# A change to a kernel

A Trainium2 kernel in Tile. Each change is traced through the code before it is run; then its result is given, and at the end why.

## The inputs

From the reference program:

~~~python
D_MODEL = 1024
BATCH = 1
SEQ = 512
DEPTH = 1
D_CONV = D_MODEL // 2
CONV_WIDTH = 31
GROUP_DIM = 64
N_HEADS = 8
N_KV_HEADS = 2
HEAD_DIM = 64
D_ATTN = N_HEADS * HEAD_DIM
D_KV = N_KV_HEADS * HEAD_DIM
WINDOW = 128
BLOCK = 128
D_IN = 2 * D_CONV + D_ATTN + 2 * D_KV
N_GROUPS = 4
EXPERTS_PER_GROUP = 8
N_EXPERTS = N_GROUPS * EXPERTS_PER_GROUP
TOP_K = 2
D_EXPERT = D_MODEL // 4
ALPHA = (2.0 * DEPTH) ** 0.25
BETA = (8.0 * DEPTH) ** -0.25
EPS = 1e-5
NEG_INF = -1e30
kernel_name = "hymba_conformer_swa_sink_hmoe_deepnorm_adaln"
_drawn_inputs = setup_inputs
def setup_inputs(seed: int = 0) -> dict:
    key = jax.random.key(seed)
    ks = jax.random.split(key, 32)
    L, D = DEPTH, D_MODEL
    nrm = lambda k, shp, s: jax.random.normal(k, shp, jnp.float32) * s
    col_scale = jnp.concatenate([
        jnp.full((2 * D_CONV,), BETA), jnp.ones((D_ATTN + D_KV,)), jnp.full((D_KV,), BETA)])
    return {
        "x": nrm(ks[0], (BATCH, SEQ, D), 1.0),
        "c": nrm(ks[1], (BATCH, D), 1.0),
        "w_ada": nrm(ks[2], (L, D, 6 * D), 0.5 * D ** -0.5),
        "b_ada": nrm(ks[3], (L, 6 * D), 0.02),
        "w_in": nrm(ks[4], (L, D, D_IN), D ** -0.5) * col_scale,
        "b_in": nrm(ks[5], (L, D_IN), 0.02),
        "conv_w": nrm(ks[6], (L, CONV_WIDTH, D_CONV), CONV_WIDTH ** -0.5),
        "conv_b": nrm(ks[7], (L, D_CONV), 0.02),
        "conv_ln_g": 1.0 + nrm(ks[8], (L, D_CONV), 0.02),
        "conv_ln_b": nrm(ks[9], (L, D_CONV), 0.02),
        "conv_out_g": 1.0 + nrm(ks[10], (L, D_CONV), 0.02),
        "sinks": nrm(ks[11], (L, N_HEADS), 0.5),
        "attn_out_g": 1.0 + nrm(ks[12], (L, D_ATTN), 0.02),
        "w_out": nrm(ks[13], (L, D_CONV + D_ATTN, D), (D_CONV + D_ATTN) ** -0.5 * BETA),
        "b_out": nrm(ks[14], (L, D), 0.02),
        "ln1_g": 1.0 + nrm(ks[15], (L, D), 0.02),
        "ln1_b": nrm(ks[16], (L, D), 0.02),
        "w_router_group": nrm(ks[17], (L, D, N_GROUPS), D ** -0.5),
        "b_router_group": nrm(ks[18], (L, N_GROUPS), 0.01),
        "w_router_expert": nrm(ks[19], (L, D, N_EXPERTS), D ** -0.5),
        "b_router_expert": nrm(ks[20], (L, N_EXPERTS), 0.01),
        "w_gate": nrm(ks[21], (L, N_EXPERTS, D, D_EXPERT), D ** -0.5 * BETA),
        "w_up": nrm(ks[22], (L, N_EXPERTS, D, D_EXPERT), D ** -0.5 * BETA),
        "w_down": nrm(ks[23], (L, N_EXPERTS, D_EXPERT, D), D_EXPERT ** -0.5 * BETA),
        "ln2_g": 1.0 + nrm(ks[24], (L, D), 0.02),
        "ln2_b": nrm(ks[25], (L, D), 0.02),
    }
def setup_inputs(seed=0):
    import zlib
    import numpy as np
    out = dict(_drawn_inputs(seed))
    spreads = {}
    factors = {'b_ada': 4.806,
     'b_in': 5.545,
     'conv_b': 7.882,
     'conv_ln_g': 8.0,
     'conv_ln_b': 8.0,
     'conv_out_g': 8.0,
     'sinks': 8.0,
     'attn_out_g': 8.0,
     'b_out': 8.0,
     'ln1_g': 2.848,
     'ln1_b': 2.85,
     'w_router_group': 4.556,
     'b_router_group': 8.0,
     'w_router_expert': 4.519,
     'b_router_expert': 8.0,
     'w_gate': 4.15,
     'w_up': 3.991,
     'w_down': 4.012,
     'ln2_g': 2.859,
     'ln2_b': 2.806}
    for name, (base, spread) in spreads.items():
        noise = np.random.default_rng([zlib.crc32(name.encode()), seed]).standard_normal(out[name].shape)
        drawn = base * np.exp(spread * noise) if base else spread * noise
        out[name] = __import__('jax').numpy.asarray(drawn.astype(out[name].dtype))
    for name, factor in factors.items():
        out[name] = (out[name] * factor).astype(out[name].dtype)
    return out
~~~

## The kernel

This version passes the check below. Parts that the changes do not touch are left out, as marked.

~~~python
from contextlib import ExitStack
import concourse.bass as bass
import concourse.tile as tile
from concourse import mybir
from concourse.masks import make_identity
from concourse._compat import with_exitstack
F32 = mybir.dt.float32
F32R = mybir.dt.float32r
BF = mybir.dt.bfloat16
I32 = mybir.dt.int32
U32 = mybir.dt.uint32
AF = mybir.ActivationFunctionType
ALU = mybir.AluOpType
ET = mybir.EngineType
AX = mybir.AxisListType
P = 128
SEQ = 512
D = 1024
NB = 4
KD = 8
NE = 32
FE = 256
DC = 512
TAPS = 31
ALPHA = 2.0 ** 0.25
EPS = 1e-5
BIGN = -1e30
NOSLOT = 4096.0
@with_exitstack
def hymba_block(ctx, tc, x, c, w_ada, b_ada, w_in, b_in, conv_w, conv_b, conv_ln_g, conv_ln_b,
# ... lines 31 to 37 left out
    def pool(name, bufs=1, **kw):
        return ctx.enter_context(tc.tile_pool(name=name, bufs=bufs, **kw))
# ... lines 40 to 44 left out
    ps = ps1.enter_context(tc.tile_pool(name="ps", bufs=1, space=bass.MemoryType.PSUM))
    mid = ExitStack()
    pm_ = mid.enter_context(tc.tile_pool(name="mid", bufs=1))
    p1 = ExitStack()
    ph = p1.enter_context(tc.tile_pool(name="ph", bufs=1, side="right"))
    pc1 = p1.enter_context(tc.tile_pool(name="cst1", bufs=1, side="right"))
    inp = ExitStack()
    pi = inp.enter_context(tc.tile_pool(name="inp", bufs=1, side="right"))
    def psA(name):
        return ps.tile([P, 512], F32, tag="A", name=name, bufs=4)
    def psB(name):
        return ps.tile([P, 512], F32, tag="B", name=name, bufs=2)
    def pstp(name):
        return ps.tile([P, 512], F32, tag="tp", name=name, bufs=2)
    def w4(name, dt=F32):
        return pr.tile([P, D], dt, tag="w4", name=name, bufs=4)
    def k2(name, dt=F32):
        return ph.tile([P, 512], dt, tag="k2", name=name, bufs=3)
    def bcast(ap, n):
        return bass.AP(tensor=ap.tensor, offset=ap.offset, ap=[[0, n]] + [list(a) for a in ap.ap])
    V, S, T, G = nc.vector, nc.scalar, nc.tensor, nc.gpsimd
    class Ring:
        def __init__(self, pl, n):
            self.pl, self.n, self.todo, self.out, self.end = pl, n, [], 0, 0
        def push(self, key, load):
            self.todo.append((key, load))
            self.pump()
        def pump(self):
            while self.todo and self.out < self.end + self.n:
                key, load = self.todo.pop(0)
                ck[key] = self.pl.tile([P, 2048], F32, tag="ck", name="ck_" + "_".join(map(str, key)))
                load(ck[key])
                self.out += 1
        def done(self, n=1):
            self.end += n
            self.pump()
    ck = {}
    RW, RS = Ring(ringW, NRW), Ring(ringS, NRS)
# ... lines 83 to 85 left out
    xacc = cst.tile([P, NB, D], F32, name="xacc")
# ... lines 87 to 93 left out
    small_loads = []
    def later_load(dst, src):
        small_loads.append((dst, src))
    def some(n):
        for _ in range(min(n, len(small_loads))):
            nc.sync.dma_start(*small_loads.pop(0))
    def stage_rows(key, src, n):
        r = nrow[0]
        rows[key] = r
        nrow[0] += n
        later_load(stg[r:r + n, :], src)
# ... lines 105 to 110 left out
    for key, src in (("bq", b_in[0, 1024:1536]), ("ag", attn_out_g[0])):
# ... lines 112 to 117 left out
    bm = pi.tile([P, 2, 512], F32, name="bm")
# ... lines 119 to 121 left out
    sinkb = pc1.tile([P, 8], F32, name="sinkb")
    later_load(sinkb, bcast(sinks[0], P))
    brb = pc1.tile([P, 40], F32, name="brb")
# ... lines 125 to 127 left out
    wr = pc1.tile([P, KD, 40], F32, name="wr")
# ... lines 129 to 131 left out
    l1g = cst.tile([P, KD], F32, name="l1g")
    later_load(l1g, ln1_g[0].rearrange("(p k) -> p k", k=KD))
    l1b = cst.tile([P, KD], F32, name="l1b")
    later_load(l1b, ln1_b[0].rearrange("(p k) -> p k", k=KD))
    def load_ada0(a, i):
        def go(t):
            src = w_ada[2 * i * P:2 * (i + 1) * P, 0:2048].rearrange("(kk p) (v h n) -> p kk v h n", kk=2, v=2, h=2)
            tv = t.rearrange("p (kk v n) -> p kk v n", kk=2, v=2)
            for kk in range(2):
                nc.sync.dma_start(tv[:, kk], src[:, kk, :, a, :])
        return go
    def load_in(c0, c1=None):
        def go(t):
            tv = t.rearrange("p (k c) -> p k c", k=KD)
            if c1 is None:
                nc.sync.dma_start(tv, w_in[:, c0:c0 + 256].rearrange("(k p) c -> p k c", p=P))
            else:
                for s, c_ in enumerate((c0, c1)):
                    nc.sync.dma_start(tv[:, :, s * P:(s + 1) * P], w_in[:, c_:c_ + P].rearrange("(k p) c -> p k c", p=P))
        return go
    def load_ada(s, k):
        return lambda t: nc.sync.dma_start(t, w_ada[k * P:(k + 1) * P, s * 2048:(s + 1) * 2048])
# ... lines 154 to 171 left out
    ident = cst.tile([P, P], F32, name="ident")
    make_identity(nc, ident)
    identb = pc1.tile([P, P], BF, name="identb")
    G.tensor_copy(identb, ident)
    sel = pc1.tile([P, 2], F32, name="sel")
    V.tensor_add(sel, ident[:, 0:64:32], ident[:, 64:128:32])
    bd = pc1.tile([P, P], F32, name="bd")
# ... lines 179 to 181 left out
    on512 = pc1.tile([P, P], F32, name="on512")
    V.memset(on512, 1.0 / DC)
    onesb = cst.tile([P, P], BF, name="onesb")
    V.memset(onesb, 1.0)
    triu = cst.tile([P, P], BF, name="triu")
    G.affine_select(out=triu, in_=onesb, pattern=[[1, P]], compare_op=ALU.is_gt, fill=0.0,
                    base=0, channel_multiplier=-1)
    maskf = k2("maskf")[:, 0:256]
    V.memset(maskf, 0.0)
    G.affine_select(out=maskf[:, 0:128], in_=maskf[:, 0:128], pattern=[[1, P]],
                    compare_op=ALU.is_gt, fill=BIGN, base=0, channel_multiplier=-1)
    G.affine_select(out=maskf[:, 128:256], in_=maskf[:, 128:256], pattern=[[-1, P]],
                    compare_op=ALU.is_ge, fill=BIGN, base=0, channel_multiplier=1)
    maskb = pc1.tile([P, 256], BF, name="maskb")
    G.tensor_copy(maskb, maskf)
    iota1 = cst.tile([P, 512], F32, name="iota1")
    G.iota(iota1, pattern=[[1, 512]], base=1, channel_multiplier=0, allow_small_or_imprecise_dtypes=True)
    iota0 = cst.tile([P, 32], F32, name="iota0")
    G.iota(iota0, pattern=[[1, 32]], base=0, channel_multiplier=0, allow_small_or_imprecise_dtypes=True)
    epst = cst.tile([P, 1], F32, name="epst")
    V.memset(epst, EPS)
    mhalf = cst.tile([P, 1], F32, name="mhalf")
    V.memset(mhalf, -0.5)
    s4 = cst.tile([P, NB, 2, 4], F32, name="s4")
# ... lines 206 to 210 left out
    colc = pc1.tile([P, 24], F32, name="colc")
    V.tensor_copy(colc, tp[:, 0:24])
    sil = pc1.tile([P, KD], F32, name="sil")
    S.activation(sil, colc[:, 0:KD], AF.Silu)
    crep = pc1.tile([P, KD, 32], F32, name="crep")
    V.tensor_copy(crep, sil[:, :, None].to_broadcast([P, KD, 32]))
    bsc1 = pc1.tile([P, KD], F32, name="bsc1")
    V.tensor_scalar(bsc1, colc[:, 16:24], 1.0, None, op0=ALU.add)
    col = pc1.tile([P, 64], F32, name="col")
    cw = pc1.tile([P, NB, 32], F32, name="cw")
    def C(key, i=0, n=1):
        r = rows[key] + i
        return col[:, r:r + n]
    def columns():
        tp = pstp("tp_stg")
        T.transpose(tp[:, 0:64], stg, ident[0:64, 0:64])
        V.tensor_copy(col, tp[:, 0:64])
        tp = pstp("tp_cw")
        for g in range(4):
            T.transpose(tp[:, g * 32:g * 32 + TAPS], cws[:, g * P:(g + 1) * P], ident[:TAPS, :TAPS])
        V.tensor_copy(cw[:, :, 0:TAPS], tp[:, :P].rearrange("p (g t) -> p g t", t=32)[:, :, 0:TAPS])
    xT = ph.tile([P, KD, SEQ], F32, tag="b16", name="xT", bufs=1)
    def x_t(k):
        tp = pstp("tp_x")
        for b in range(NB):
            T.transpose(tp[:, b * P:(b + 1) * P], xacc[:, b, k * P:(k + 1) * P], ident)
        (V.tensor_copy if k % 2 else S.copy)(xT[:, k, :], tp)
    def ada0(acc, a, i):
        t = ck["a0", a, i].rearrange("p (kk v n) -> p kk v n", kk=2, v=2)
        for kk in range(2):
            for v in range(2):
                j = 2 * kk + v
                T.matmul(acc[j * 32:(j + 1) * 32, :], crep[:, 2 * i + kk, :], t[:, kk, v, :], start=i == 0,
                         stop=i == 3, tile_position=(0, j * 32))
        RS.done()
    sh1 = pc1.tile([P, KD], F32, name="sh1")
    sc1 = pc1.tile([P, KD], F32, name="sc1")
    def finish0(acc, a):
        ms = k2("ms0")
        V.tensor_copy(ms, acc)
        pc = pstp("pc0")[:, 0:8]
        for q in range(4):
            T.matmul(pc[:, 2 * q:2 * q + 2], ms[:, q * P:(q + 1) * P], sel, start=True, stop=True)
        pv = pc.rearrange("p (q v) -> p v q", v=2)
        ks = slice(4 * a, 4 * a + 4)
        V.tensor_add(sc1[:, ks], pv[:, 1, :], bsc1[:, ks])
        V.tensor_add(sh1[:, ks], pv[:, 0, :], colc[:, 8 + 4 * a:12 + 4 * a])
    hh = pi.tile([P, KD, SEQ], F32R, name="hh")
    hl = pi.tile([P, KD, SEQ], F32R, name="hl")
    def h_hi(k):
        S.activation(hh[:, k, :], xT[:, k, :], AF.Identity, bias=sh1[:, k:k + 1], scale=sc1[:, k:k + 1])
    def h_lo(k):
        V.tensor_scalar(xT[:, k, :], xT[:, k, :], sc1[:, k:k + 1], sh1[:, k:k + 1], op0=ALU.mult, op1=ALU.add)
        V.tensor_sub(hl[:, k, :], xT[:, k, :], hh[:, k, :].bitcast(F32))
    vp = pm_.tile([P, 4, 30 + SEQ], F32, name="vp")
    V.memset(vp[:, :, 0:30], 0.0)
    kT = pm_.tile([P, SEQ], F32, name="kT")
    vt = pm_.tile([P, NB, P], F32, name="vt")
    units = []
    def src_u(g, half):
        return lambda: [ck["u", g].rearrange("p (k c) -> p k c", k=KD)[:, :, half * P:(half + 1) * P]]
    def src_q(j):
        return lambda: [ck["q", s].rearrange("p (k c) -> p k c", k=KD)[:, :, j * 64:(j + 1) * 64] for s in range(2)]
    def src_kv(half):
        return lambda: [ck["kv",].rearrange("p (k c) -> p k c", k=KD)[:, :, half * P:(half + 1) * P]]
    def split(u, a):
        srcs = units[u][1]()
        hi, lo = [pi.tile([P, 512], F32R, tag="w2", name=n, bufs=8).rearrange("p (k c) -> p k c", k=4)
                  for n in ("whi", "wlo")]
        w = P // len(srcs)
        for i, src in enumerate(srcs):
            cs = slice(i * w, (i + 1) * w)
            S.activation(hi[:, :, cs], src[:, 4 * a:4 * a + 4, :], AF.Copy)
            V.tensor_sub(lo[:, :, cs], src[:, 4 * a:4 * a + 4, :], hi[:, :, cs].bitcast(F32))
        return hi, lo
    def mm(acc, w, a):
        hi, lo = w
        for i, (l, r) in enumerate(((hi, hh), (lo, hh), (hi, hl))):
            for k in range(4):
                T.matmul(acc, l[:, k, :], r[:, 4 * a + k, :], start=a == 0 and i == 0 and k == 0,
                         stop=a == 1 and i == 2 and k == 3)
    vtaps, ptaps = [], []
    def conv_groups(gs):
        yps = {}
        def v(g, j):
            if j == 0:
                V.tensor_scalar(y[:, g, :], vp[:, g, 0:SEQ], cw[:, g, 0:1], C("cb", g), op0=ALU.mult, op1=ALU.add)
            else:
                V.scalar_tensor_tensor(y[:, g, :], vp[:, g, j:j + SEQ], cw[:, g, j:j + 1], y[:, g, :],
                                       op0=ALU.mult, op1=ALU.add)
        def p(g, j):
            if j == 1:
                yps[g] = pm_.tile([P, SEQ], F32, tag="yp", name="yp", bufs=2)
                S.activation(yps[g], vp[:, g, j:j + SEQ], AF.Copy, scale=cw[:, g, j:j + 1])
                return
            t = pm_.tile([P, SEQ], F32, tag="yt", name="yt", bufs=2)
            S.activation(t, vp[:, g, j:j + SEQ], AF.Copy, scale=cw[:, g, j:j + 1])
            G.tensor_tensor(yps[g], yps[g], t, op=ALU.add)
        def m(g):
            G.tensor_tensor(y[:, g, :], y[:, g, :], yps[g], op=ALU.add)
# ... lines 311 to 314 left out
    def fill(nv, np_):
        for lst, n in ((vtaps, nv), (ptaps, np_)):
            for _ in range(min(n, len(lst))):
                lst.pop(0)()
    held = {}
    def post_ua(g, acc):
        held[g] = acc
    def post_ub(g, acc):
        sg = pm_.tile([P, 512], F32, tag="sg", name="sg", bufs=2)
        S.activation(sg, acc, AF.Sigmoid, bias=C("bu", 4 + g))
        V.scalar_tensor_tensor(vp[:, g, 30:], held[g], C("bu", g), sg, op0=ALU.add, op1=ALU.mult)
        if g % 2:
            conv_groups((g - 1, g))
        RW.done()
    def post_q(j, acc):
        S.activation(qT[:, j, :], acc, AF.Identity, bias=C("bq", j))
        if j == 3:
            RW.done(2)
    def post_k(acc):
        S.activation(kT, acc, AF.Identity, bias=C("bkv", 0))
    def post_v(acc):
        vT = pm_.tile([P, 512], F32, tag="sg", name="vT", bufs=2)
        S.activation(vT, acc, AF.Identity, bias=C("bkv", 1))
        tp = pstp("tp_v")
        for b in range(NB):
            T.transpose(tp[:, b * P:(b + 1) * P], vT[:, b * P:(b + 1) * P], ident)
        V.tensor_copy(vt.rearrange("p b c -> p (b c)"), tp)
        RW.done()
# ... lines 343 to 349 left out
    modd = dram.tile([2, 4, 512], F32, name="modd")
    flat = modd.rearrange("s j n -> s (j n)")
# ... lines 352 to 367 left out
    def step(n):
        for _ in range(n):
            next(lat, None)
# ... lines 371 to 400 left out
    y = ph.tile([P, KD, SEQ], F32, tag="b16", name="y", bufs=1)
# ... lines 402 to 419 left out
    sh2 = cst.tile([P, KD], F32, name="sh2")
    sc2 = cst.tile([P, KD], F32, name="sc2")
# ... lines 422 to 425 left out
    pa_ = att.enter_context(tc.tile_pool(name="att", bufs=1, side="right", reuse_waits="tile"))
    def load_wo(o):
        def go(t):
            tv = t.rearrange("p (k c) -> p k c", k=2)
            if o < 2:
                nc.sync.dma_start(tv, w_out[o * 256:(o + 1) * 256, :].rearrange("(k p) c -> p k c", p=P))
            else:
                wv = w_out[512:1024, :].rearrange("(s j c) n -> s c j n", s=2, j=4)
                for s in range(2):
                    nc.sync.dma_start(tv[s * 64:(s + 1) * 64], wv[s][:, 2 * (o - 2):2 * (o - 1), :])
        return go
# ... lines 437 to 440 left out
    def exp_table():
        i = S.preload_act_table_set("natural_log_exp_and_others")
        tc.keep_in_program_order(i)
        tc.issue_after(i)
    def rstd(pm, nm):
        rt = pa_.tile([P, 512], F32, tag="t2", name=nm, bufs=4)
        S.activation(rt, pm, AF.Ln, bias=epst)
        S.activation(rt, rt, AF.Exp, scale=-0.5)
        return rt
    sinkj = pc1.tile([P, 8], F32, name="sinkj")
# ... lines 451 to 468 left out
    def soft(b):
        k0 = 0 if b else 1
        sp = st_[b]
        ex = pa_.tile([P, 4, 2, 256], F32, tag="ex", name="ex", bufs=2)
        nm = pa_.tile([P, 8], F32, tag="nm", name="nm", bufs=2)
        es = pa_.tile([P, 8], F32, tag="es", name="es", bufs=2)
        rs = pa_.tile([P, 8], F32, tag="rs", name="rs", bufs=2)
# ... lines 476 to 497 left out
    def values(b):
# ... lines 499 to 501 left out
        for kt in range(k0, 2):
            for s in range(2):
# ... lines 504 to 506 left out
                pT = pa_.tile([P, 512], F32, tag="pT", name="pT", bufs=4)
# ... lines 508 to 514 left out
        sq = pa_.tile([P, 512], F32, tag="t2", name="sqa", bufs=4)
        S.activation(sq, po, AF.Square)
        st_[b] = po, sq
    def att_rms(b):
        po, sq = st_[b]
        pm = pstp("pm")
        T.matmul(pm, bd, sq, start=True, stop=True)
        rt = rstd(pm, "rta")
        for j in range(4):
            js = slice(j * P, (j + 1) * P)
            V.scalar_tensor_tensor(yA[:, j, b * P:(b + 1) * P], po[:, js], C("ag", j), rt[:, js],
                                   op0=ALU.mult, op1=ALU.mult)
    def conv_mean():
        pm = pstp("lnm")
        for g in range(4):
            T.matmul(pm, on512, y[:, g, :], start=g == 0, stop=g == 3)
        for g in range(4):
            V.tensor_sub(y[:, g, :], y[:, g, :], pm)
            S.activation(vp[:, g, 0:512], y[:, g, :], AF.Square)
    def conv_norm():
        pv = pstp("lnv")
        for g in range(4):
            T.matmul(pv, on512, vp[:, g, 0:512], start=g == 0, stop=g == 3)
        rc = rstd(pv, "rc")
        for g in range(4):
            V.tensor_mul(y[:, g, :], y[:, g, :], rc)
    def conv_silu():
        for g in range(4):
            i = S.activation(y[:, g, :], y[:, g, :], AF.Silu, bias=C("cbb", g), scale=C("cg", g))
            tc.keep_in_program_order(i)
            if g == 0:
                tc.issue_after(i)
        exp_table()
        for g in range(4):
            S.activation(vp[:, g, 0:512], y[:, g, :], AF.Square)
    def conv_rms():
        pms = []
        for g in range(4):
            pms.append(psA("rm"))
            T.matmul(pms[g], bd, vp[:, g, 0:512], start=True, stop=True)
        for g in range(4):
            rt = rstd(pms[g], "rtr")
            V.scalar_tensor_tensor(y[:, g, :], y[:, g, :], C("cog", g), rt, op0=ALU.mult, op1=ALU.mult)
# ... lines 558 to 580 left out
    if "yc" in dbg:
        nc.sync.dma_start(dbg["yc"], y)
    mid.close()
    att.close()
    ringB = pool("ringB", NRB, reuse_waits="tile")
    rws = ExitStack()
    pr = rws.enter_context(tc.tile_pool(name="rows", bufs=1, side="right", reuse_waits="tile"))
    row = {}
    for nm_, src in (("g1", flat[0, 0:1024]), ("bo", b_out[0]), ("lg", ln1_g[0]), ("lb", ln1_b[0])):
        row[nm_] = pr.tile([P, D], F32, name="r" + nm_)
        nc.sync.dma_start(row[nm_], bcast(src, P))
    G.tensor_tensor(row["bo"], row["bo"], row["g1"], op=ALU.mult)
    for b in range(NB):
        V.scalar_tensor_tensor(xacc[:, b, :], xacc[:, b, :], ALPHA, row["bo"], op0=ALU.mult, op1=ALU.add)
    G.tensor_scalar(row["lg"], row["lg"], ALPHA, None, op0=ALU.mult)
    G.tensor_scalar(row["lb"], row["lb"], ALPHA, None, op0=ALU.mult)
    seq = [ringW] * NRW + [ringS] * (NRS - 4) + [ringB] * NRB + [ringS] * 4
    NR = len(seq)
    nck = [0]
    W = {}
    def echunk(name, dt=F32):
        t = seq[nck[0] % NR].tile([P, 2048], dt, tag="ck", name=name)
        nck[0] += 1
        return t
    def load_gu(e, a):
        t = echunk(f"gu{e}_{a}").rearrange("p (m k f) -> p m k f", m=2, k=4)
        for m, w in enumerate((w_gate, w_up)):
            nc.sync.dma_start(t[:, m], w[e].rearrange("(p k) f -> p k f", k=KD)[:, 4 * a:4 * a + 4, :])
        W[e, a] = t
    def load_dn(e):
        t = echunk(f"dn{e}").rearrange("p (k n) -> p k n", k=2)
        nc.sync.dma_start(t, w_down[e].rearrange("(k p) n -> p k n", p=P))
        W[e, 2] = t
    loads = []
    for q in range(8):
        es = [8 * j + q for j in range(4)]
        for e in es:
            loads += [lambda e=e, a=a: load_gu(e, a) for a in range(2)] + [lambda e=e: load_dn(e)]
    def emit_loads(upto):
        while loads and nck[0] < upto:
            loads.pop(0)()
    emit_loads(NR - 4)
    xhd = dram.tile([SEQ, D], F32, name="xhd")
# ... lines 624 to 629 left out
    Gc = cst.tile([P, KD], F32, name="Gc")
    Bc = cst.tile([P, KD], F32, name="Bc")
    Aall = cst.tile([P, NB, 32], BF, name="Aall")
    def router_weights():
        tc.keep_in_program_order(V.tensor_scalar(sc2, sc2, 1.0, None, op0=ALU.add))
        V.tensor_mul(Gc, l1g, sc2)
        V.tensor_mul(Bc, l1b, sc2)
        V.tensor_add(Bc, Bc, sh2)
        Bb = w4("Bb").rearrange("p (k t) -> p k t", k=KD)
        V.tensor_copy(Bb, Bc[:, :, None].to_broadcast([P, KD, P]))
        pl = pstp("tp_rb")
        for k in range(KD):
            T.matmul(pl[:, 0:40], Bb[:, k, :], wr[:, k, :], start=k == 0, stop=k == KD - 1)
        V.tensor_add(brb, brb, pl[:, 0:40])
        V.tensor_mul(wr, wr, Gc[:, :, None].to_broadcast([P, KD, 40]))
    def small(nm, n, dt=F32):
        return pr.tile([P, n], dt, tag=f"s_{nm}{n}", name=nm, bufs=2 if nm in ("mv", "ve", "rst", "nmr", "st") else 1)
    sx = {}
    def oproj(b, hf):
        t = xacc[:, b, :]
        if hf == 0:
            sx[b, "st"] = small("st", 12)
        st = sx[b, "st"]
        fs = slice(hf * 512, (hf + 1) * 512)
# ... lines 654 to 657 left out
        V.tensor_mul(tm, po, row["g1"][:, fs])
        V.tensor_add(t[:, fs], t[:, fs], tm)
        V.bn_stats(st[:, hf * 6:(hf + 1) * 6], t[:, fs])
    def norm1(b):
        t = xacc[:, b, :]
        mv = small("mv", 2)
        V.bn_aggr(mv, sx[b, "st"])
        ve = small("ve", 1)
        V.tensor_scalar(ve, mv[:, 1:2], EPS, None, op0=ALU.add)
        rst = small("rst", 1)
        G.tensor_tensor(rst, ve, mhalf, op=ALU.pow)
        nmr = small("nmr", 1)
        V.scalar_tensor_tensor(nmr, mv[:, 0:1], -1.0, rst, op0=ALU.mult, op1=ALU.mult)
        xh = w4("xh")
        xhv = xh.rearrange("t (k p) -> t p k", p=P)
        tv = t.rearrange("t (p k) -> t p k", k=KD)
        h = P if b < NB - 1 else P // 2
        S.activation(xhv[:, 0:h], tv[:, 0:h], AF.Identity, bias=nmr, scale=rst)
        if h < P:
            V.tensor_scalar(xhv[:, h:], tv[:, h:], rst, nmr, op0=ALU.mult, op1=ALU.add)
        nc.sync.dma_start(xhd[b * P:(b + 1) * P, :], xh)
        G.tensor_tensor(tv, xhv, row["lg"].rearrange("t (p k) -> t p k", k=KD), op=ALU.mult)
        G.tensor_tensor(t, t, row["lb"], op=ALU.add)
        sx[b, "xh"] = xh
    def logits(b, pl):
        xh = sx[b, "xh"]
        xhT = w4("xhT").rearrange("p (k t) -> p k t", k=KD)
        for hf in range(2):
            tp = pstp("tp_h")
            for q in range(4):
                T.transpose(tp[:, q * P:(q + 1) * P], xh[:, (4 * hf + q) * P:(4 * hf + q + 1) * P], ident)
            (V.tensor_copy if hf else S.copy)(xhT[:, 4 * hf:4 * hf + 4, :].rearrange("p k t -> p (k t)"), tp)
        for k in range(KD):
            T.matmul(pl, xhT[:, k, :], wr[:, k, :], start=k == 0, stop=k == KD - 1)
    def route(bs, pl, back):
        n = len(bs)
        b0 = bs[0]
        lg = small("lg", 40 * n).rearrange("p (b c) -> p b c", b=n)
        V.tensor_add(lg, pl, brb[:, None, :].to_broadcast([P, n, 40]))
        g8 = small("g8", 8 * n).rearrange("p (b c) -> p b c", b=n)
        gi = small("gi", 8 * n, U32).rearrange("p (b c) -> p b c", b=n)
# ... lines 699 to 720 left out
        E = small("E", 64 * n).rearrange("p (c e) -> p c e", e=32)
# ... lines 722 to 736 left out
        es = small("es", n)
# ... lines 738 to 749 left out
        V.tensor_scalar(rk, rk, 1.0, None, op0=ALU.add)
        for i, b in enumerate(bs):
            L = pr.tile([P, 2, 4, 32], F32R, tag="L", name="L", bufs=2)
# ... lines 753 to 756 left out
            for k in range(2):
                R = k2("R", F32R)
# ... lines 759 to 768 left out
    def nothing():
        pass
# ... lines 771 to 782 left out
    NS = 8 + 4 * 32
    tk = cst.tile([P, NS], F32, name="tk")
    gt = cst.tile([P, NS], F32, name="gt")
    tk2 = cst.tile([P, 32], F32, name="tk2")
    gt2 = cst.tile([P, 32], F32, name="gt2")
    ixa = cst.tile([P, NS], F32, name="ixa")
    idx = cst.tile([P, NS], I32, name="idx")
    def index(c0, c1):
        V.tensor_scalar(ixa[:, c0:c1], tk[:, c0:c1], 0.0, NOSLOT, op0=ALU.is_equal, op1=ALU.mult)
        V.scalar_tensor_tensor(idx[:, c0:c1], tk[:, c0:c1], -1.0, ixa[:, c0:c1], op0=ALU.add, op1=ALU.add)
# ... lines 793 to 795 left out
    p1.close()
    mo = pool("mo", side="right", reuse_waits="tile")
    xgb, xgx = [], []
    for lst, n in ((xgb, 1), (xgx, NX + 1)):
        for i in range(n):
            t = mo.tile([P, D], F32, name=f"xg{n}_{i}")
            G.memset(t, 0.0)
            lst.append(t)
    def gather(slot, t, r=P):
        G.indirect_dma_start(out=t[0:r], out_offset=None, in_=xhd,
                             in_offset=bass.IndirectOffsetOnAxis(ap=idx[0:r, slot:slot + 1], axis=0),
                             bounds_check=SEQ - 1, oob_is_err=False)
# ... lines 808 to 810 left out
    cnt = cst.tile([P, 32], I32, name="cnt")
    V.tensor_copy(cnt, pcn)
    tmp = mo.tile([P, 4, 512], F32, name="gs")
# ... lines 814 to 830 left out
    V.tensor_copy(tmp[:, 3, :], psx)
    xsl = tmp[:, 3, :].rearrange("p (j a e) -> p j a e", j=4, a=4)
    V.tensor_copy(tk[:, 8:NS].rearrange("p (j e) -> p j e", j=4), xsl[:, :, 0, :])
    index(8, NS)
    V.tensor_add(gt[:, 8:NS].rearrange("p (j e) -> p j e", j=4), xsl[:, :, 1, :], xsl[:, :, 2, :])
    if "xhd" in dbg:
        nc.sync.dma_start(dbg["xhd"], xhd)
        nc.sync.dma_start(dbg["x1d"].rearrange("(b p) n -> p b n", p=P), xacc)
        nc.sync.dma_start(dbg["tk"], tk)
        nc.sync.dma_start(dbg["gt"], gt)
        nc.sync.dma_start(dbg["cnt"], cnt)
    ps1.close()
    pe = pool("pe", space=bass.MemoryType.PSUM, reuse_waits="tile")
    def psR(name):
        return pe.tile([P, 512], F32, tag="r", name=name, bufs=7)
    ctx.enter_context(tc.manual_schedule())
    g2r = mo.tile([P, D], F32, name="g2r")
    nc.sync.dma_start(g2r, bcast(flat[1, 1024:2048], P))
    sel2 = mo.tile([P, 64], F32, name="sel2")
    V.tensor_add(sel2, ident[:, 0:64], ident[:, 64:128])
    def to_xt(xg, nm="x", n=P):
        xt = mo.tile([P, KD, P], F32, name="xt" + nm)[:, :, 0:n]
        for hf in range(2):
            tp = psR("tp_g")
            for q in range(4):
                T.transpose(tp[:, q * n:(q + 1) * n], xg[0:n, (4 * hf + q) * P:(4 * hf + q + 1) * P], ident[0:n, 0:n])
            for q in range(4):
                k = 4 * hf + q
                if q < XTA:
                    S.activation(xt[:, k, :], tp[:, q * n:(q + 1) * n], AF.Identity, bias=Bc[:, k:k + 1],
                                 scale=Gc[:, k:k + 1])
                else:
                    V.tensor_scalar(xt[:, k, :], tp[:, q * n:(q + 1) * n], Gc[:, k:k + 1], Bc[:, k:k + 1],
                                    op0=ALU.mult, op1=ALU.add)
        return xt
    def one_hot(tcol):
        oh = mo.tile([P, SEQ], F32R, tag="oh", name="oh", bufs=NOH)
        V.tensor_scalar(oh, iota1, tcol, None, op0=ALU.is_equal)
        return oh
    def fold(e, eng=G):
        eng.tensor_tensor(W[e, 2], W[e, 2], g2r[:, None, :].to_broadcast([P, 2, D]), op=ALU.mult)
    def scaled(pys, gate):
        ys = []
        for n in range(2):
            yh = mo.tile([P, 512], F32R, tag="yh", name="yh", bufs=2)
            yl = mo.tile([P, 512], F32R, tag="yl", name="yl", bufs=2)
            S.activation(yh, pys[n], AF.Copy, scale=gate)
            V.scalar_tensor_tensor(yl, pys[n], gate, yh.bitcast(F32), op0=ALU.mult, op1=ALU.subtract)
            ys.append((yh, yl))
        return ys
    def add(pc, b, n):
        fs = slice(n * 512, (n + 1) * 512)
        V.tensor_add(xacc[:, b, fs], xacc[:, b, fs], pc)
    def combine(oh, ys):
        for n in range(2):
            pcs = [psR("pc") for b in range(NB)]
            for i in range(2):
                for b, pc in enumerate(pcs):
                    T.matmul(pc, oh[:, b * P:(b + 1) * P], ys[n][i], start=i == 0, stop=i == 1)
            for b, pc in enumerate(pcs):
                add(pc, b, n)
    def extra(slot, e, xt):
        at = mo.tile([P, 2, P], F32, tag="at", name="at", bufs=1)
        oh = one_hot(tk[:, slot:slot + 1])
        def a_t(a, k):
            tp = psR("tp_a")
            T.transpose(tp[:, 0:P], a, ident)
            V.tensor_copy(at[:, k, :], tp[:, 0:P])
        gus = [psR("gu0"), psR("gu1")]
        for h in range(2):
            for k in range(KD):
                T.matmul(gus[h][:, 0:FE], xt[:, k, :], W[e, k // 4][:, :, k % 4, h * P:(h + 1) * P],
                         start=k == 0, stop=k == KD - 1)
                if h and k == 4:
                    a_t(a, 0)
            a = mo.tile([P, P], F32, tag="a", name="a", bufs=2)
            S.activation(a, gus[h][:, 0:P], AF.Silu)
            V.tensor_mul(a, a, gus[h][:, P:FE])
        pys = [psR("py0"), psR("py1")]
        for k in range(2):
            if k:
                a_t(a, 1)
            for n in range(2):
                T.matmul(pys[n], at[:, k, :], W[e, 2][:, k, n * 512:(n + 1) * 512], start=k == 0, stop=k == 1)
        combine(oh, scaled(pys, gt[:, slot:slot + 1]))
    def extra64(e, xt):
        at = mo.tile([P, 2, P], F32, tag="at", name="at", bufs=1)
        oh = one_hot(tk2[:, e:e + 1])
        def part(h):
            gp = psR("gp2")
            for k in range(4):
                for i in range(2):
                    T.matmul(gp[i * 64:(i + 1) * 64, 0:FE], xt[:, 2 * k + i, :],
                             W[e, k // 2][:, :, (2 * k + i) % 4, h * P:(h + 1) * P],
                             start=k == 0, stop=k == 3, tile_position=(0, i * 64))
            gs = mo.tile([P, FE], F32, tag="gs2", name="gs2", bufs=2)
            S.copy(gs, gp[:, 0:FE])
            return gs
        def act(h, gs):
            ag = psR("ag")
            for i in range(2):
                T.matmul(ag[:, i * 64:(i + 1) * 64], gs[:, i * P:(i + 1) * P], sel2, start=True, stop=True)
            a = mo.tile([P, P], F32, tag="a", name="a", bufs=2)[:, 0:64]
            S.activation(a, ag[:, 0:64], AF.Silu)
            V.tensor_mul(at[:, h, 0:64], a, ag[:, 64:128])
        gs0 = part(0)
        gs1 = part(1)
        act(0, gs0)
        act(1, gs1)
        pys = [psR("py0"), psR("py1")]
        for n in range(2):
            for k in range(2):
                T.matmul(pys[n][k * 64:(k + 1) * 64, :], at[:, k, 0:64], W[e, 2][:, k, n * 512:(n + 1) * 512],
                         start=True, stop=True, tile_position=(0, k * 64))
        combine(oh, scaled(pys, gt2[:, e:e + 1]))
    ENG = [ET.PE, ET.Activation, ET.DVE, ET.Pool]
    ns = {}
    def count(e, engines):
        return nc.values_load(cnt[0:1, e:e + 1], min_val=0, max_val=SEQ, engines=engines,
                              skip_runtime_bounds_check_because="counts of 512 tokens")
    def counts(q):
        if q < 8:
            ns[q] = [count(8 * j + q, ENG) for j in range(4)]
    def fetch(q, j):
        e = 8 * j + q
        n = count(e, [ET.Pool])
        with tc.If(n > 32):
            with tc.If(n > 96) as big:
                gather(8 + e, xgx[j])
            with big.Else():
                gather(8 + e, xgx[j], 64)
    def more(q, j, n):
        e = 8 * j + q
        bufs = [xgx[j], xgx[NX]]
        def block(b):
            if b < 3:
                with tc.If(n > 32 + P * (b + 1)):
                    gather(8 + 32 * (b + 1) + e, bufs[(b + 1) % 2])
            extra(8 + 32 * b + e, e, to_xt(bufs[b % 2]))
            if b < 3:
                with tc.If(n > 32 + P * (b + 1)):
                    block(b + 1)
        with tc.If(n > 32):
            with tc.If(n > 96) as big:
                block(0)
            with big.Else():
                extra64(e, to_xt(bufs[0], n=64))
    def base(q, es, xt, mid, nxt):
        oh = one_hot(tk[:, q:q + 1])
        gu = pe.tile([P, 512], F32, name="gub")
        for k in range(KD):
            for j, e in enumerate(es):
                T.matmul(gu[j * 32:(j + 1) * 32, :], xt[:, k, j * 32:(j + 1) * 32], W[e, k // 4][:, :, k % 4, :],
                         start=k == 0, stop=k == KD - 1, tile_position=(0, j * 32))
            if k == 3:
                mid()
        a = mo.tile([P, FE], F32, name="ab")
        S.activation(a, gu[:, 0:FE], AF.Silu)
        V.tensor_mul(a, a, gu[:, FE:2 * FE])
        xt = nxt()
        at = mo.tile([P, 2, P], F32, name="atb")
        tp = psR("tp_a")
        for k in range(2):
            T.transpose(tp[:, k * P:(k + 1) * P], a[:, k * P:(k + 1) * P], ident)
        V.tensor_copy(at.rearrange("p k t -> p (k t)"), tp[:, 0:2 * P])
        pys = []
        for n in range(2):
            py = psR("py")
            for k in range(2):
                for j, e in enumerate(es):
                    T.matmul(py[j * 32:(j + 1) * 32, :], at[:, k, j * 32:(j + 1) * 32],
                             W[e, 2][:, k, n * 512:(n + 1) * 512], start=k == 0, stop=k == 1,
                             tile_position=(0, j * 32))
            pys.append(py)
        return xt, oh, scaled(pys, gt[:, q:q + 1])
    counts(0)
    for j in range(4):
        fetch(0, j)
    xt = to_xt(xgb[0], "b")
    for q in range(8):
        es = [8 * j + q for j in range(4)]
        if q < 7:
            gather(q + 1, xgb[0])
        for j in range(4):
            fold(es[j])
            more(q, j, ns[q][j])
            if q < 7:
                fetch(q + 1, j)
        xt, oh, ys = base(q, es, xt, lambda: counts(q + 1), (lambda: to_xt(xgb[0], "b")) if q < 7 else (lambda: None))
        if q < 7:
            combine(oh, ys)
        emit_loads(12 * (q + 1) + NR)
    rows2 = echunk("rw").rearrange("p (a n) -> p a n", a=2)
    for i, src in enumerate((ln2_g[0], ln2_b[0])):
        nc.sync.dma_start(rows2[:, i, :], bcast(src, P))
    for b in range(NB):
        t = xacc[:, b, :]
        for n in range(2):
            pc = psR("pc")
            for i in range(2):
                T.matmul(pc, oh[:, b * P:(b + 1) * P], ys[n][i], start=i == 0, stop=i == 1)
            add(pc, b, n)
        st = mo.tile([P, 12], F32, tag="stf", name="stf", bufs=2)
        for hf in range(2):
            V.bn_stats(st[:, hf * 6:(hf + 1) * 6], t[:, hf * 512:(hf + 1) * 512])
        mv = mo.tile([P, 2], F32, tag="mvf", name="mvf", bufs=2)
        V.bn_aggr(mv, st)
        ve = mo.tile([P, 1], F32, tag="vef", name="vef", bufs=2)
        V.tensor_scalar(ve, mv[:, 1:2], EPS, None, op0=ALU.add)
        rst = mo.tile([P, 1], F32, tag="rstf", name="rstf", bufs=2)
        G.tensor_tensor(rst, ve, mhalf, op=ALU.pow)
        nmr = mo.tile([P, 1], F32, tag="nmrf", name="nmrf", bufs=2)
        V.scalar_tensor_tensor(nmr, mv[:, 0:1], -1.0, rst, op0=ALU.mult, op1=ALU.mult)
        S.activation(t, t, AF.Identity, bias=nmr, scale=rst)
        V.tensor_mul(t, t, rows2[:, 0, :])
        V.tensor_add(t, t, rows2[:, 1, :])
        nc.sync.dma_start(out[b * P:(b + 1) * P, :], t)
TCK = dict(schedule_with_timeline_sim=True)
NPT = 12
NVF = 5
NPF = 3
NRW = 3
NRS = 5
NRB = 7
NX = 4
NOH = 2
XTA = 4
_INS = ['x', 'c', 'w_ada', 'b_ada', 'w_in', 'b_in', 'conv_w', 'conv_b', 'conv_ln_g', 'conv_ln_b',
        'conv_out_g', 'sinks', 'attn_out_g', 'w_out', 'b_out', 'ln1_g', 'ln1_b', 'w_router_group',
        'b_router_group', 'w_router_expert', 'b_router_expert', 'w_gate', 'w_up', 'w_down', 'ln2_g', 'ln2_b']
_OUTS = [((1, 512, 1024), 'float32')]
def kernel(**inputs):
# ... lines 1063 to 1067 left out
    for name in _INS:
        a = _np.ascontiguousarray(inputs[name])
        arrays[f"in_{name}_dram"] = a
        args.append(nc.dram_tensor(f"in_{name}_dram", a.shape, mybir.dt.from_np(a.dtype), kind="ExternalInput").ap())
    for i, (shape, dtype) in enumerate(_OUTS):
        dt = mybir.dt.from_np(_np.dtype(dtype))
        args.append(nc.dram_tensor(f"out_{i}_dram", shape, dt, kind="ExternalOutput").ap())
# ... lines 1075 to 1079 left out
~~~

## The check

Each version is built for the chip and then run in the instruction-level simulator with its race detector on. The run must end, and the outputs must be finite and agree with the reference within bounds. A version can fail by a data race, a semaphore race, a deadlock, NaN or inf, wrong values, a read of memory that it has not written, or a refusal by the build. The simulator fills memory that was never written with NaN and refuses most reads of bytes that still belong to an earlier tile. Tile gives a tile its slot at its first write; tiles of one tag take their slots in the order in which the code first writes them, while other ready work may be reordered; a deadlock over slots is found when the kernel is built. The race detector takes semaphore waits and drains, with what follows from them, as order. Queue order serves between TensorE's matmuls and transposes, except in the row-tile case below; on another engine it does not order a compute instruction's write after an earlier compute instruction's read, whatever the distance. It also counts as data races, when nothing orders them, two engines on one PSUM bank and 32-partition quadrant, reads included; two matmuls from different row tiles of one tiling mode into one bank and quadrant; and two Pool instructions in which different Q7 cores both read or both write the same 16 partitions, the cores being counted from each operand's start partition. A wait on an engine's compute instruction covers its earlier compute instructions. Most reads of SBUF or PSUM bytes last written under another tensor's name are refused, padding included.

## Change 1, to the kernel above

~~~diff
--- before.py
+++ after.py
@@ -869,13 +869,19 @@
         return oh
     def fold(e, eng=G):
         eng.tensor_tensor(W[e, 2], W[e, 2], g2r[:, None, :].to_broadcast([P, 2, D]), op=ALU.mult)
-    def scaled(pys, gate):
+    def scaled(pys, gate, g2=False):
         ys = []
         for n in range(2):
             yh = mo.tile([P, 512], F32R, tag="yh", name="yh", bufs=2)
             yl = mo.tile([P, 512], F32R, tag="yl", name="yl", bufs=2)
-            S.activation(yh, pys[n], AF.Copy, scale=gate)
-            V.scalar_tensor_tensor(yl, pys[n], gate, yh.bitcast(F32), op0=ALU.mult, op1=ALU.subtract)
+            if g2:
+                t = tmp[:, n, :]
+                V.scalar_tensor_tensor(t, pys[n], gate, g2r[:, n * 512:(n + 1) * 512], op0=ALU.mult, op1=ALU.mult)
+                S.copy(yh, t)
+                V.tensor_sub(yl, t, yh.bitcast(F32))
+            else:
+                S.activation(yh, pys[n], AF.Copy, scale=gate)
+                V.scalar_tensor_tensor(yl, pys[n], gate, yh.bitcast(F32), op0=ALU.mult, op1=ALU.subtract)
             ys.append((yh, yl))
         return ys
     def add(pc, b, n):
@@ -912,7 +918,7 @@
                 a_t(a, 1)
             for n in range(2):
                 T.matmul(pys[n], at[:, k, :], W[e, 2][:, k, n * 512:(n + 1) * 512], start=k == 0, stop=k == 1)
-        combine(oh, scaled(pys, gt[:, slot:slot + 1]))
+        combine(oh, scaled(pys, gt[:, slot:slot + 1], e % 8 == 7))
     def extra64(e, xt):
         at = mo.tile([P, 2, P], F32, tag="at", name="at", bufs=1)
         oh = one_hot(tk2[:, e:e + 1])
@@ -942,7 +948,7 @@
             for k in range(2):
                 T.matmul(pys[n][k * 64:(k + 1) * 64, :], at[:, k, 0:64], W[e, 2][:, k, n * 512:(n + 1) * 512],
                          start=True, stop=True, tile_position=(0, k * 64))
-        combine(oh, scaled(pys, gt2[:, e:e + 1]))
+        combine(oh, scaled(pys, gt2[:, e:e + 1], e % 8 == 7))
     ENG = [ET.PE, ET.Activation, ET.DVE, ET.Pool]
     ns = {}
     def count(e, engines):
@@ -975,76 +981,108 @@
                 block(0)
             with big.Else():
                 extra64(e, to_xt(bufs[0], n=64))
-    def base(q, es, xt, mid, nxt):
+    def base(q, xt):
+        es = [8 * j + q for j in range(4)]
+        last = q == 7
         oh = one_hot(tk[:, q:q + 1])
         gu = pe.tile([P, 512], F32, name="gub")
-        for k in range(KD):
-            for j, e in enumerate(es):
-                T.matmul(gu[j * 32:(j + 1) * 32, :], xt[:, k, j * 32:(j + 1) * 32], W[e, k // 4][:, :, k % 4, :],
-                         start=k == 0, stop=k == KD - 1, tile_position=(0, j * 32))
-            if k == 3:
-                mid()
+        def gate_up(ks, js):
+            for k in ks:
+                for j in js:
+                    T.matmul(gu[j * 32:(j + 1) * 32, :], xt[:, k, j * 32:(j + 1) * 32], W[es[j], k // 4][:, :, k % 4, :],
+                             start=k == 0, stop=k == KD - 1, tile_position=(0, j * 32))
+        def down(py, n, js):
+            for k in range(2):
+                for j in js:
+                    T.matmul(py[j * 32:(j + 1) * 32, :], at[:, k, j * 32:(j + 1) * 32],
+                             W[es[j], 2][:, k, n * 512:(n + 1) * 512], start=k == 0, stop=k == 1,
+                             tile_position=(0, j * 32))
+        if last:
+            gate_up(range(KD), range(3))
+            gate_up(range(KD), [3])
+        else:
+            gate_up(range(4), range(4))
+            counts(q + 1)
+            gate_up(range(4, KD), range(4))
         a = mo.tile([P, FE], F32, name="ab")
         S.activation(a, gu[:, 0:FE], AF.Silu)
         V.tensor_mul(a, a, gu[:, FE:2 * FE])
-        xt = nxt()
+        if last:
+            more(q, 3, ns[q][3])
+            nxt = [[residual(b, n) for n in range(2)] for b in range(2)]
+        else:
+            nxt = to_xt(xgb[0], "b")
         at = mo.tile([P, 2, P], F32, name="atb")
         tp = psR("tp_a")
         for k in range(2):
             T.transpose(tp[:, k * P:(k + 1) * P], a[:, k * P:(k + 1) * P], ident)
         V.tensor_copy(at.rearrange("p k t -> p (k t)"), tp[:, 0:2 * P])
-        pys = []
-        for n in range(2):
-            py = psR("py")
-            for k in range(2):
-                for j, e in enumerate(es):
-                    T.matmul(py[j * 32:(j + 1) * 32, :], at[:, k, j * 32:(j + 1) * 32],
-                             W[e, 2][:, k, n * 512:(n + 1) * 512], start=k == 0, stop=k == 1,
-                             tile_position=(0, j * 32))
-            pys.append(py)
-        return xt, oh, scaled(pys, gt[:, q:q + 1])
+        pys = [psR("py") for n in range(2)]
+        for js in [[0, 1, 2], [3]] if last else [[0, 1, 2, 3]]:
+            for n in range(2):
+                down(pys[n], n, js)
+        return nxt, oh, scaled(pys, gt[:, q:q + 1], last)
+    def residual(b, n):
+        pc = psR("pc")
+        T.matmul(pc, ident, xacc[:, b, n * 512:(n + 1) * 512], start=True, stop=False)
+        return pc
     counts(0)
     for j in range(4):
         fetch(0, j)
     xt = to_xt(xgb[0], "b")
     for q in range(8):
-        es = [8 * j + q for j in range(4)]
         if q < 7:
             gather(q + 1, xgb[0])
         for j in range(4):
-            fold(es[j])
-            more(q, j, ns[q][j])
+            if q < 7:
+                fold(8 * j + q)
+            if q < 7 or j < 3:
+                more(q, j, ns[q][j])
             if q < 7:
                 fetch(q + 1, j)
-        xt, oh, ys = base(q, es, xt, lambda: counts(q + 1), (lambda: to_xt(xgb[0], "b")) if q < 7 else (lambda: None))
+        xt, oh, ys = base(q, xt)
         if q < 7:
             combine(oh, ys)
         emit_loads(12 * (q + 1) + NR)
     rows2 = echunk("rw").rearrange("p (a n) -> p a n", a=2)
     for i, src in enumerate((ln2_g[0], ln2_b[0])):
         nc.sync.dma_start(rows2[:, i, :], bcast(src, P))
+    def f_small(nm, n):
+        return mo.tile([P, n], F32, tag=nm, name=nm, bufs=2)
+    def f_add(b):
+        G.tensor_tensor(xacc[:, b, :], xacc[:, b, :], rows2[:, 1, :], op=ALU.add)
+        nc.sync.dma_start(out[b * P:(b + 1) * P, :], xacc[:, b, :])
+    pcs = xt
     for b in range(NB):
+        if b >= len(pcs):
+            pcs.append([residual(b, n) for n in range(2)])
+        st = f_small("stf", 12)
+        for n in range(2):
+            pc = pcs[b][n]
+            for i in range(2):
+                T.matmul(pc, oh[:, b * P:(b + 1) * P], ys[n][i], start=False, stop=i == 1, skip_group_check=True)
+            V.bn_stats(st[:, n * 6:(n + 1) * 6], pc)
+        mv = f_small("mvf", 2)
+        V.bn_aggr(mv, st)
+        ve = f_small("vef", 1)
+        V.tensor_scalar(ve, mv[:, 1:2], EPS, None, op0=ALU.add)
+        rst = f_small("rstf", 1)
+        G.tensor_tensor(rst, ve, mhalf, op=ALU.pow)
+        if b:
+            f_add(b - 1)
         t = xacc[:, b, :]
         for n in range(2):
-            pc = psR("pc")
-            for i in range(2):
-                T.matmul(pc, oh[:, b * P:(b + 1) * P], ys[n][i], start=i == 0, stop=i == 1)
-            add(pc, b, n)
-        st = mo.tile([P, 12], F32, tag="stf", name="stf", bufs=2)
-        for hf in range(2):
-            V.bn_stats(st[:, hf * 6:(hf + 1) * 6], t[:, hf * 512:(hf + 1) * 512])
-        mv = mo.tile([P, 2], F32, tag="mvf", name="mvf", bufs=2)
-        V.bn_aggr(mv, st)
-        ve = mo.tile([P, 1], F32, tag="vef", name="vef", bufs=2)
-        V.tensor_scalar(ve, mv[:, 1:2], EPS, None, op0=ALU.add)
-        rst = mo.tile([P, 1], F32, tag="rstf", name="rstf", bufs=2)
-        G.tensor_tensor(rst, ve, mhalf, op=ALU.pow)
-        nmr = mo.tile([P, 1], F32, tag="nmrf", name="nmrf", bufs=2)
-        V.scalar_tensor_tensor(nmr, mv[:, 0:1], -1.0, rst, op0=ALU.mult, op1=ALU.mult)
-        S.activation(t, t, AF.Identity, bias=nmr, scale=rst)
-        V.tensor_mul(t, t, rows2[:, 0, :])
-        V.tensor_add(t, t, rows2[:, 1, :])
-        nc.sync.dma_start(out[b * P:(b + 1) * P, :], t)
+            fs = slice(n * 512, (n + 1) * 512)
+            V.scalar_tensor_tensor(t[:, fs], pcs[b][n], mv[:, 0:1], rows2[:, 0, fs], op0=ALU.subtract, op1=ALU.mult)
+        if b < NB - 1:
+            S.activation(t, t, AF.Copy, scale=rst)
+        else:
+            V.scalar_tensor_tensor(t[:, 0:512], t[:, 0:512], rst, rows2[:, 1, 0:512], op0=ALU.mult, op1=ALU.add)
+            S.activation(t[:, 512:D], t[:, 512:D], AF.Copy, scale=rst)
+            G.tensor_tensor(t[:, 512:D], t[:, 512:D], rows2[:, 1, 512:D], op=ALU.add)
+            for n in range(2):
+                fs = slice(n * 512, (n + 1) * 512)
+                nc.sync.dma_start(out[b * P:(b + 1) * P, fs], t[:, fs])
 TCK = dict(schedule_with_timeline_sim=True)
 NPT = 12
 NVF = 5
~~~

### Trace

1. Hunks in order.
- `scaled`: a `g2` path. DVE writes `tmp[:, n, :]` from PSUM `pys[n]` and `g2r`; ACT copies to `yh`; DVE writes `yl`.
- `extra`, `extra64`: pass `g2 = e % 8 == 7`.
- `base`: for q = 7, `gub` and the `py` tiles are filled in order j = 0..2, then j = 3. `more(7, 3)` moves inside. Four `residual` tiles of tag "r" (bufs=7) open early.
- `residual`: an identity matmul of `xacc` into a `pc` tile, `start=True, stop=False`.
- Main loop: no `fold` for q = 7; `more(7, 3)` skipped there.
- Final loop: accumulation onto `pcs[b][n]`, `bn_stats` from PSUM, a new normalisation, `f_add(b - 1)`, and separate stores for b = 3.

2. Is g2 applied once for q = 7? Experts 7, 15, 23 and 31 have `e % 8 == 7` and lose their `fold`. Their outputs pass through `scaled(..., e % 8 == 7)` in `extra` and `extra64`, and `scaled(..., last)` in `base`. y·gate·g2 along output columns equals a·(Wdn·g2)·gate, and `g2r[:, n*512:(n+1)*512]` matches the columns of `pys[n]`. For q < 7 `fold` remains and g2 is False. The scaling is right.

3. Operands of the g2 path. `V.scalar_tensor_tensor(t, pys[n], gate, g2r[...])` has one tensor input in PSUM. The Trainium skill, "PSUM — Partial Sum Buffer", allows VectorE at most one tensor input from PSUM, so this is legal. `gate` and `g2r` start at partition 0. `tmp` is `[P, 4, 512]` in `mo`, still open. `tmp[:, n, :]` is written by DVE under its own name before `S.copy` reads it. Its printed earlier readers, `tk` and `gt`, read `tmp[:, 3, :]` on DVE, a different slice. Lines 814 to 830 also use `tmp` and are left out. Later reuse of the same tile is tracked by Tile, which generates the semaphores.

4. Gate/up reorder. For q = 7, j = 3 starts after j = 0..2 finish k = 7. Each j writes partitions 32j..32j+31, one quadrant. The same skill page says a first matmul clears the written-bits only over the bank and the quadrants it writes. So j = 3's `start` leaves quadrants 0 to 2 alone. The same holds for `down`. All these matmuls use `tile_position=(0, j*32)`, row tile 0, so queue order serves. For q < 7, `counts(q + 1)` still comes after k = 3.

5. Moving `more(7, 3)` between `a` and `at`. In `mo` it uses tags "a", "at", "oh", "yh", "yl", "gs2" and the tile "xtx". There `base` holds "ab" and one "oh". With NOH = 2, `base`'s `oh` holds one slot and `extra`'s takes the other, released after its `combine`. Inside `more`, the blocks run one after another, each with one `oh`. `W[31, 2]` is unfolded for both users. `xgx[3]` was gathered by `fetch(7, 3)` during q = 6. The `add` calls of `more` write `xacc` before `residual` reads it in program order, so the residual includes them.

6. Slots of tag "r", 7 banks, for q = 7. `more(7, 3)` starts with none held. Its tiles are as in the passing code: at most 2 `pys` plus 4 `pcs`. Afterwards, in order of first write:
- residual (0,0), (0,1), (1,0), (1,1): 4 held.
- `tp_a`: 5, released after the copy into `at`.
- `py` n=0: 6th allocation; `py` n=1: 7th. All fit even with `tp_a` unreleased.
- `scaled` releases both `py`, leaving 4 held.
- b = 0 and b = 1 use existing tiles, since `len(pcs)` is 2.
- b = 2 appends two tiles, in slots freed by `tp_a` and `py`, whose readers come earlier.
- b = 3: `len(pcs)` is 3, so two more are appended. One free slot is left, and the other comes from `pcs[0]`, last read by DVE in trip b = 0, earlier in program order.
Does the free-pool allocation create a cycle? Every wait points back to an earlier instruction. `gub` is the eighth bank, as before. No deadlock follows.

7. Open accumulation groups. Each `pc` is `[P, 512]` fp32, a whole bank. The identity matmul with `start=True` writes all 128 partitions × 512 columns and sets every bit. The intervening `start` matmuls and transposes go to other live tiles, hence other banks. The later `start=False` matmuls add `oh.T @ yh` and `oh.T @ yl`. The residual uses fp32 operands and the others float32r. The Trainium skill does not say that mixing these in one group is refused. `skip_group_check=True` addresses a group check whose code is not printed. Both matmul kinds use K = 128 on the full array.

8. Final loop order and hazards. `bn_stats` and the subtract read `pc` on DVE only, after the `stop` matmul, so no second engine shares the bank. `residual(b, n)` reads `xacc[:, b]` before DVE overwrites `t[:, fs]`. That write also depends on `pcs[b][n]`, which follows the PE read. `scalar_tensor_tensor` has one PSUM tensor, with `mv` and `rows2` in SBUF at partition 0. The tags stf, mvf, vef and rstf keep bufs=2. `rst` of trip b is read by ACT in trip b, and the slot is needed again at b + 2. The Pool instructions work on 128 partitions from 0, so each core touches its own 16.

9. Arithmetic. ((pc − mean)·g)·rst + β equals the reference form. Trip b = 0 scales block 0 with no `f_add`. Trip b = 1 runs `f_add(0)`, b = 2 runs `f_add(1)`, and b = 3 runs `f_add(2)`. Block 3 adds β on DVE for columns 0..511, and on Pool after the ACT scale for columns 512..1023. It then stores both halves. All 512 rows of `out` are written once. `S.activation(..., AF.Copy, scale=rst)` uses a pointer scale, the form already used with `scale=gate`. The residual passes through an fp32 PE matmul. The kernel's transposes and fp32 matmuls already carry such data, so the error should be at fp32 rounding level.

10. Names. `at` in `down` is bound before the first call, and `residual` is defined before `base` runs. For q = 7, `xt` becomes a list of two lists and is used only as `pcs`; `gate_up` closed over `base`'s own parameter. `emit_loads(96 + NR)` finds no loads left. `rows2` takes the same ring slot as before, released when that chunk's last reader ends, and all readers of `W` precede the final loop. SBUF shrinks slightly, as "nmrf" is gone.

11. Weighing. No fault is certain or shown possible by the printed lines. The riskiest new access is the accumulation onto `pcs[0]` and `pcs[1]`, left open across `tp_a` and the `py` matmuls. It is closed by `pc = psR("pc")`, which gives each its own bank, with `start=True` over the full bank. The slot peak is 7 of 7 and fits. The remaining uncertainty is how the group check treats the open group. The version should pass.

Verdict before the run: it passes the check (chance of passing: 77 in 100).

### Result

The version deadlocked.

~~~text
DeadlockException: Deadlock detected!
Tile oh_19806 (needed by I-19780, BassTileConditionalBlock from kernel.py::979) is waiting for a slot of tag 'oh' (without tag= or offset=, a tile's tag is its name) of pool 'mo' (bufs=2); only 1 of that tag's slots is held (by oh_19742), but this control-flow block can't start until as many are free as its body uses.
If the tiles on a line above must be live at the same time, raise bufs= for their tag or give some of them another tag.
  line 1113, in kernel: with tile.TileContext(nc, **TCK) as tc:
~~~

## Trying a fix

The block at line 979, `with tc.If(n > 32):` in `more`, cannot start: its body needs more free slots of tag 'oh' than are left. Of bufs=2, `oh_19742` holds one, so one is free. For q = 7, `base` first writes its `oh` at its top and reads it only in the final loop, while the moved `more(q, 3, ns[q][3])` now stands between. The nested `block` calls create up to four one-hots, and the block waits at entry for as many free slots as its body uses, which step 5 did not count. Before the change, every `more` ran with no base `oh` live. The repair must free both slots at entry. Raising `NOH` costs space and may raise the body's need as well, so writing `oh` after the block is surer. No other tag printed in `more` is held there.

~~~diff
--- before.py
+++ after.py
@@ -985,5 +985,4 @@
         es = [8 * j + q for j in range(4)]
         last = q == 7
-        oh = one_hot(tk[:, q:q + 1])
         gu = pe.tile([P, 512], F32, name="gub")
         def gate_up(ks, js):
@@ -1013,4 +1012,5 @@
         else:
             nxt = to_xt(xgb[0], "b")
+        oh = one_hot(tk[:, q:q + 1])
         at = mo.tile([P, 2, P], F32, name="atb")
         tp = psR("tp_a")
~~~

At `more(7, 3)` the one-hot of q = 6 has had its last use in `combine`, so both 'oh' slots are free. Nothing between the old and the new place reads `base`'s `oh`, and `tk` is unchanged. No tile or space is added. Tag "r" has no live tile at the block and peaks at 7 of 7 afterwards. The main risk is a second fault that the build error hid, such as the open group mixing fp32 with float32r matmuls. Chance of passing: 84 in 100.

The patched version stopped with an error in the simulator.

~~~text
RuntimeError: Attempt to read from psum tensor pc_20299 but that data is in the middle of an accumulation group. 
~~~

### A second try, on top of the first

The slot deadlock is gone: the kernel now builds and runs, and a fault that it hid shows. The simulator refuses a read of `pc_20299` inside an accumulation group. `residual` names its tile "pc" and opens a group with `start=True, stop=False`. The final loop adds `oh` times `ys[n][0]` and `ys[n][1]`, and the second has `stop=True`, but both carry `skip_group_check=True`. The first reader after them is `V.bn_stats`. As the stop precedes that read, the likely cause is that a skipped matmul leaves the group record alone, so the opening stays unmatched. The repair can let the stop close the group that `residual` opened. Dropping the skip does so and leaves every check on. `stop=True` in `residual` would declare an unfinished sum complete.

~~~diff
--- before.py
+++ after.py
@@ -1061,5 +1061,5 @@
             pc = pcs[b][n]
             for i in range(2):
-                T.matmul(pc, oh[:, b * P:(b + 1) * P], ys[n][i], start=False, stop=i == 1, skip_group_check=True)
+                T.matmul(pc, oh[:, b * P:(b + 1) * P], ys[n][i], start=False, stop=i == 1)
             V.bn_stats(st[:, n * 6:(n + 1) * 6], pc)
         mv = f_small("mvf", 2)
~~~

Each `pc` bank then sees one ordinary group of three matmuls over the same 128 partitions and 512 columns: start, middle, stop. `bn_stats` reads it after the stop. Groups open in several banks at once already pass in `combine`. The new risk is that the group check objects to a group that starts with fp32 operands and goes on with float32r ones, which no printed group does. Wrong values in the new normalisation seem less likely. Chance of passing: 82 in 100.

The patched version passed the check.

The run confirms the two edits together; the first alone did not pass, the second was not run alone, and the patched version was not run on a chip. Moving `one_hot` cures the deadlock and gives up only its early start. Dropping `skip_group_check=True` leaves every matmul's operands, `start` and `stop` as written and turns the group check back on. How a skipped matmul is recorded stays an inference. `stop=True` in `residual`, with the skip kept, is untested.

## Why change 1 failed

The deciding rule is the message's own: a control-flow block starts only when its tag has as many free slots as its body uses. In the original kernel `combine(oh, ys)` had finished with the previous `oh` before any `more`, so both slots could be free.

The second fault has its own rule: the simulator refuses a read of PSUM data that is in the middle of a group which a `start` taking part in the group check opened, until a `stop` is recorded as closing it. The last run bears out that a `stop` in a matmul that takes part in the group check closes the group. On trn2 the last-matmul flag has no observable effect and a synchronised read of a partial sum is allowed, so the second edit only satisfies the check: the matmuls compute the same sums with it or without it.

On a chip. The build stops while the instructions are being ordered, so no program exists and nothing reaches a chip.

The trace in hindsight. Step 5 reached the right place and closed it wrongly: "With NOH = 2, `base`'s `oh` holds one slot and `extra`'s takes the other, released after its `combine`." It did not ask what the block needs at entry. Step 6 noted for tag "r" that the block "starts with none held", but the same test was never applied to "oh". The count for "r" holds, yet "No deadlock follows" covers only that tag.

Step 11's "No fault is certain or shown possible by the printed lines" is false. Step 7 came near the second fault: it named `skip_group_check=True`, but only as addressing a check whose code is not printed, and did not ask whether the `stop` still closes the group that `residual` opens without that flag. The patched version passed with the scaling of step 2 and the arithmetic of step 9 in place.

To carry over. When a call that contains `tc.If` is moved, list every tag its body allocates and check that the tiles of that tag which are written before the block and read after it leave as many slots free at entry as the body uses. When an accumulation group is opened by one matmul and closed by another, let the closing matmul take part in the group check if the opening one does.
